# A change to a kernel

A Trainium2 kernel in Tile. Each change is traced through the code before it is run; then its result is given, and at the end why.

## The inputs

From the reference program:

~~~python
D_MODEL = 1024
BATCH = 1
SEQ = 1024
DEPTH = 1
DEC_BATCH = 8
DEC_SEQ = 8
PAST_LEN = 256
PAGE_SIZE = 128
D_RNN = D_MODEL
N_LRU_BLOCKS = 8
LRU_BLOCK = D_RNN // N_LRU_BLOCKS
LRU_CONV_W = 4
LRU_C = 8.0
N_HEADS = 8
HEAD_DIM = D_MODEL // (2 * N_HEADS)
V_DIM = 2 * HEAD_DIM
QK_WIDTH = N_HEADS * 2 * HEAD_DIM
V_WIDTH = N_HEADS * V_DIM
Q_BLOCK = 128
N_MEM = 256
MEM_HEADS = 4
MEM_HEAD_DIM = D_MODEL // MEM_HEADS
MEM_WIDTH = MEM_HEADS * MEM_HEAD_DIM
N_BRANCH = 3
D_FF = 3 * D_MODEL
FFN_CONV_W = 3
RMS_EPS = 1e-6
NEG_INF = -1e30
IN_SPLITS = (D_RNN, D_RNN, QK_WIDTH, QK_WIDTH, V_WIDTH, MEM_WIDTH, N_BRANCH * D_MODEL)
IN_WIDTH = sum(IN_SPLITS)
kernel_name = "hawk_diffattn_memxattn_convffn_step"
_first_inputs = setup_inputs
_narrow_inputs = setup_inputs
~~~

The reference program's inputs, by name, type and shape:

~~~text
x_prompt: float32 [1, 1024, 1024]
x_sample: float32 [8, 8, 1024]
mem_prompt: float32 [1, 256, 1024]
cache_k: float32 [1, 20, 128, 8, 2, 64]
cache_v: float32 [1, 20, 128, 8, 128]
page_table: int32 [8, 2]
cache_mem_k: float32 [1, 8, 256, 4, 256]
cache_mem_v: float32 [1, 8, 256, 4, 256]
state_lru_h: float32 [1, 8, 1024]
state_lru_conv: float32 [1, 8, 3, 1024]
state_ffn_conv: float32 [1, 8, 2, 6144]
g_pre_mix: float32 [1, 1024]
w_in: float32 [1, 1024, 9216]
w_lru_conv: float32 [1, 4, 1024]
b_lru_conv: float32 [1, 1024]
w_rg_a: float32 [1, 8, 128, 128]
b_rg_a: float32 [1, 1024]
w_rg_i: float32 [1, 8, 128, 128]
b_rg_i: float32 [1, 1024]
lru_lambda: float32 [1, 1024]
lambda_q1: float32 [1, 64]
lambda_k1: float32 [1, 64]
lambda_q2: float32 [1, 64]
lambda_k2: float32 [1, 64]
g_subln: float32 [1, 128]
g_mem: float32 [1, 1024]
w_mem_kv: float32 [1, 1024, 2048]
w_br_lru: float32 [1, 1024, 1024]
w_br_attn: float32 [1, 1024, 1024]
w_br_mem: float32 [1, 1024, 1024]
w_out: float32 [1, 1024, 1024]
g_post_mix: float32 [1, 1024]
g_pre_ffn: float32 [1, 1024]
w_up: float32 [1, 1024, 6144]
w_ffn_conv: float32 [1, 3, 6144]
b_ffn_conv: float32 [1, 6144]
w_down: float32 [1, 3072, 1024]
g_post_ffn: float32 [1, 1024]
~~~

## The kernel

This version passes the check below. Parts that the changes do not touch are left out, as marked.

~~~python
from collections import deque
from contextlib import ExitStack
import concourse.bass as bass
import concourse.tile as tile
from concourse import mybir
from concourse._compat import with_exitstack
F32 = mybir.dt.float32
F32R = mybir.dt.float32r
I32 = mybir.dt.int32
AF = mybir.ActivationFunctionType
ALU = mybir.AluOpType
AX = mybir.AxisListType.X
D = 1024
NC = 8
TP = 1024
TS = 64
T = TP + TS
NB = 8
NH = 8
NMH = 4
NFF = 24
GROUPS = ((0, 384), (384, 384), (768, 320))
EPS = 1e-6
NEG = -1e30
LAM_INIT = 0.8 - 0.6 * 1.0
SLOT = 1088
NSLOT = 42
NFG = 4
PRAW = 3
PSP = 2
PRT = 2
LX2 = 3
LX1 = 0
OS = (2, 3, 4, 4, 4)
TB = 10
RA = (1.7, 0.9)
RV = (1.7, 0.9)
RC = (1.6, 1.4)
RG = (1.0, 2.0)
RH = (1.5, 1.5)
SUM = 3
BC = 5
NY1 = 1
AVL = 6
LT = 3
YT = 8
WD = 4
XD = 5
RU = (1.5, 2.0)
NYF = 4
RP = 1.0
OPA = 2
NP1 = 2
LAG0 = 3
RB = (1.0, 1.0)
NY2 = 1
RO = 1.5
MD = 2
RD = 2.0
RF = 0.5
@with_exitstack
def layer_step(ctx: ExitStack, tc: tile.TileContext, a: dict, outs: list):
    nc = tc.nc
    pe, act, dve, pool, sp = nc.tensor, nc.scalar, nc.vector, nc.gpsimd, nc.sync
    cpool = ctx.enter_context(tc.tile_pool(name="const", bufs=1))
    spool = ctx.enter_context(tc.tile_pool(name="slots", bufs=NSLOT))
    mpool = ctx.enter_context(tc.tile_pool(name="small", bufs=1))
    ppool = ctx.enter_context(tc.tile_pool(name="psum", bufs=8, space=bass.MemoryType.PSUM))
    dpool = ctx.enter_context(tc.tile_pool(name="dram", bufs=1, space=bass.MemoryType.DRAM))
    uid = [0]
    def nm(p):
        uid[0] += 1
        return f"{p}{uid[0]}"
    def slot(shape=(128, T), dt=F32, name="s"):
        n = 1
        for d in shape[1:]:
            n *= d
        assert n <= SLOT
        return spool.tile(list(shape), dt, tag="s", name=nm(name))
    def bank(shape=(128, 512)):
        return ppool.tile(list(shape), F32, tag="b", bufs=8, name=nm("ps"))
    def tmp(n, dt=F32, bufs=TB):
        return mpool.tile([128, 384], dt, tag="t384", bufs=bufs, name=nm("t"))
    def tiny(n, bufs=24):
        return mpool.tile([128, 8], F32, tag="tiny", bufs=bufs, name=nm("y"))
    def const(shape, dt=F32, name="c"):
        return cpool.tile(list(shape), dt, name=nm(name))
    def f(x):
        return x.bitcast(F32)
# ... lines 90 to 92 left out
    def later(fn, delay=1):
        later_q.append([delay, fn])
    lanes = (deque(), deque())
    side = lanes[0]
    def tick():
        for e in list(later_q):
            e[0] -= 1
        while later_q and later_q[0][0] < 0:
            later_q.popleft()[1]()
    def advance(lane):
        for gen in list(lane):
            try:
                tail = next(gen)
            except StopIteration:
                lane.remove(gen)
                continue
            if not tail:
                break
    credit = [0.0, 0.0]
    def pump(*rates, tk=True):
        if tk:
            tick()
        for i, r in enumerate(rates):
            credit[i] += r
            while credit[i] >= 1.0:
                credit[i] -= 1.0
                advance(lanes[i])
    def drain(which=(0, 1)):
        while any(lanes[i] for i in which):
            tick()
            for i in which:
                advance(lanes[i])
    last_mm = [None]
    def load(dst, src):
        ins = sp.dma_start(dst, src)
        if last_mm[0] is not None:
            tc.add_manual_dep(ins.ins, last_mm[0].ins.name,
                              mybir.DependencyInfo(mybir.DependencyClass.NoSync, mybir.DependencyReason.SCHED_ONLY),
                              reason="queue order")
    def split(src, hi, lo, on_lo=None):
        act.copy(hi, src)
        (on_lo or dve).tensor_tensor(lo, src, f(hi), ALU.subtract)
    def mm3(ps, lh, ll, rh, rl, start, stop):
        pe.matmul(ps, lhsT=lh, rhs=rh, start=start, stop=False)
        pe.matmul(ps, lhsT=lh, rhs=rl, start=False, stop=False)
        last_mm[0] = pe.matmul(ps, lhsT=ll, rhs=rh, start=False, stop=stop)
# ... lines 139 to 150 left out
    def cols(w, c0, width=128, k0=0, kn=8):
        return (w[k0 * 128:(k0 + kn) * 128, c0:c0 + width].rearrange("(k p) m -> p k m", p=128),
                [128, kn, width])
    class Stream:
        def __init__(self):
            self.specs = []
            self.raw = {}
            self.hl = {}
            self.i = 0
        def load(self, i):
            if i < len(self.specs) and i not in self.raw and i not in self.hl:
                src, shape = self.specs[i][1]
                t = slot(shape, F32, "wr")
                load(t, src)
                self.raw[i] = t
        def split(self, i):
            if i < len(self.specs) and i not in self.hl:
                self.load(i)
                t = self.raw.pop(i)
                shape = self.specs[i][1][1]
                hi = slot(shape, F32R, "wh")
                lo = slot(shape, F32R, "wl")
                (dve.tensor_copy if i == 1 else act.copy)(hi, t)
                eng = dve if self.specs[i][0][0] in ("mkv", "o") and i % 2 else pool
                eng.tensor_tensor(lo, t, f(hi), ALU.subtract)
                self.hl[i] = (hi, lo)
        def get(self, key):
            i = self.i
            assert self.specs[i][0] == key, (self.specs[i][0], key)
            self.split(i)
            self.i += 1
            return self.hl.pop(i)
        def ahead(self, raw=2, sp_=1, end=None):
            n = raw + sp_ if end is None else max(0, min(raw + sp_, end - self.i))
            for j in range(min(sp_, n)):
                self.split(self.i + j)
            for j in range(sp_, n):
                self.load(self.i + j)
    W = Stream()
    w_in = a["w_in"][0]
# ... lines 191 to 193 left out
    OFF = dict(x=0, y=D, q=2 * D, k=3 * D, v=4 * D, c=5 * D, g=6 * D)
    def add(key, spec):
        W.specs.append((key, spec))
    for p in range(8):
        for kb in range(2):
            add(("mkv", p, kb), cols(w_mkv, p * 256, 256, kb * 4, 4))
    for c in range(NC):
        add(("y", c), cols(w_in, OFF["y"] + c * 128))
        add(("x", c), cols(w_in, OFF["x"] + c * 128))
    def add_br(b, wname, lag):
        for j in range(NC + lag):
            if j < NC:
                add(("g", b, j), cols(w_in, OFF["g"] + b * D + j * 128))
            if j >= lag:
                add(("b", b, j - lag), cols(a[wname][0], (j - lag) * 128))
    LAG = 2
    LRU_LAG = 3
    add_br(0, "w_br_lru", LAG0)
    for hp in range(4):
        for h in (2 * hp, 2 * hp + 1):
            add(("q", h), cols(w_in, OFF["q"] + h * 128))
            add(("k", h), cols(w_in, OFF["k"] + h * 128))
            if h % 2 == 0:
                for kb in range(2):
                    add(("v", hp, kb), cols(w_in, OFF["v"] + hp * 256, 256, kb * 4, 4))
    for c in range(NC):
        add(("c", c), cols(w_in, OFF["c"] + c * 128))
    add_br(1, "w_br_attn", NC)
    add_br(2, "w_br_mem", LAG)
    O_START = len(W.specs)
    for k in range(NC):
        add(("o", k), cols(a["w_out"][0], 0, D, k, 1))
    NG = NFF // NFG
# ... lines 227 to 232 left out
    PV = {}
    NPV = [0, 0]
    small = deque()
    def put_small(n):
        for _ in range(n):
            if small:
                sp.dma_start(*small.popleft())
    for i, keys in enumerate((("g_mem", "g_pre_mix"),
                              ("b_lru_conv", "w_lru_conv", "b_rg_a", "b_rg_i", "lru_lambda", "g_post_mix",
                               "g_pre_ffn", "g_post_ffn", "g_subln"))):
        for key in keys:
# ... lines 244 to 256 left out
    for i, key in enumerate(("lambda_q1", "lambda_k1", "lambda_q2", "lambda_k2")):
        small.append((lrow[:, i, :], a[key].to_broadcast([128, 64])))
    strow = slot([32, 1024], name="strow")
    small.append((strow[0:8, :], a["state_lru_h"].rearrange("o b d -> (o b) d")))
# ... lines 261 to 270 left out
    tiles = [(t, 128) for t in range(8)] + [(8, 64)]
    gtiles = (tiles[0:3], tiles[3:6], tiles[6:9])
    xin = {}
    def load_x(gi):
        for t, n in gtiles[gi]:
            x = slot([128, D], name="xt")
            src = a["x_prompt"][0, t * 128:(t + 1) * 128, :] if t < 8 else \
                a["x_sample"].rearrange("b t d -> (b t) d")
            sp.dma_start(x[:n], src)
            xin[t] = x
            put_small(2)
# ... lines 282 to 289 left out
    def tok_rstd(t, n, ss_col):
        junk = slot([128, D], name="junk")
        act.activation(out=junk[:n], in_=t[:n], func=AF.Square, accum_out=ss_col)
        v = tiny(1)
        pool.tensor_scalar(out=v[:n, 0:1], in0=ss_col, scalar1=1.0 / D, scalar2=EPS, op0=ALU.mult, op1=ALU.add)
        r = tiny(1)
        pool.tensor_tensor(r[:n, 0:1], v[:n, 0:1], mhalf[:n, 0:1], ALU.pow)
        return r
    def bcast_cols(parts):
        ps = bank()
        o = 0
        for ap, n in parts:
            pe.transpose(ps[:, o:o + n], in_=ap.to_broadcast([n, 128]), identity=ident[:n, :n])
            o += n
        return ps, o
    pv = [const([128, 16], name="pv0"), const([128, NPV[1]], name="pv1")]
    def put_params(i):
        ps = bank()
        n = NPV[i]
        pe.transpose(ps[:, 0:n], in_=rows[i][0:n, :], identity=ident[:n, :n])
        act.copy(pv[i], ps[:, 0:n])
    def P(key, c=0):
        i, o = PV[key]
        return pv[i][:, o + c:o + c + 1]
# ... lines 314 to 387 left out
        ps, _ = bcast_cols(rr)
# ... lines 389 to 402 left out
    def dense(wh, wl, ah, al, g, nk=8, rate=()):
        g0, gn = GROUPS[g]
        ps = bank()
        for k in range(nk):
            if k == nk // 2:
                pump(*[r / 2 for r in rate], tk=False)
            mm3(ps[:, 0:gn], wh(k), wl(k), ah[k][:, g0:g0 + gn], al[k][:, g0:g0 + gn], k == 0, k == nk - 1)
        return ps
    def unit(key, evac, ah=hh, al=hl, gs=(0, 1, 2), rate=(1.0,), raw=2, w=None):
        wh, wl = w or W.get(key)
        for n, g in enumerate(gs):
            ps = dense(lambda k: wh[:, k, :], lambda k: wl[:, k, :], ah, al, g, rate=rate)
            evac(g, ps)
            if n == 0:
                W.ahead(raw)
            pump(*[r / 2 for r in rate])
    def units(keys, evacs, ah, al, seq, rate=(1.0,), between=None):
        ws = [W.get(k) for k in keys]
        for n, gs in enumerate(seq):
            if n:
                between(n)
            for (wh, wl), evac in zip(ws, evacs):
                for g in gs:
                    ps = dense(lambda k: wh[:, k, :], lambda k: wl[:, k, :], ah, al, g)
                    evac(g, ps)
                    pump(*rate)
        W.ahead(1)
    mk_d = [dpool.tile([128, 2, 256], F32, name=f"mkd{h}") for h in range(NMH)]
    mv_d = [dpool.tile([128, 2, 256], F32, name=f"mvd{h}") for h in range(NMH)]
    def mem_tail(p, kv):
        ps = bank([128, 2, 256])
        for dc in range(2):
            for t in range(2):
                pe.transpose(ps[:, dc, t * 128:(t + 1) * 128], in_=kv[:, t, dc * 128:(dc + 1) * 128], identity=ident)
        kt = slot([128, 2, 256], name="mkt")
        act.copy(kt, ps)
        act.dma_start(mk_d[p], kt)
# ... lines 440 to 476 left out
    def finish():
        drain()
        for e in list(later_q):
            e[1]()
        later_q.clear()
# ... lines 482 to 489 left out
    XP = 3 + TP
# ... lines 491 to 494 left out
    def spad(hist):
        return mpool.tile([128, NB, 11], F32, tag="spad", bufs=6, name=nm("sp"))[:, :, 0:8 + hist]
    def evac_pad(pad, sv, hist, g, ps):
        g0, gn = GROUPS[g]
        n = min(gn, TP - g0)
        act.copy(pad[:, hist + g0:hist + g0 + n], ps[:, 0:n])
        if g == 2:
            act.copy(sv[:, :, hist:], ps[:, n:n + TS].rearrange("p (b t) -> p b t", b=NB))
    def s3(x):
        return x[:, TP:T].rearrange("p (b t) -> p b t", b=NB)
    def conv(pad, sv, hist, out, wcol, bcol, g0=0, g1=T):
        n = min(g1, TP)
        for j in range(hist + 1):
            for o, i in ((out[:, g0:n], pad[:, j + g0:j + n]), (s3(out), sv[:, :, j:j + 8]))[:2 if g1 == T else 1]:
                if j == 0:
                    dve.tensor_scalar(out=o, in0=i, scalar1=wcol(0), scalar2=bcol, op0=ALU.mult, op1=ALU.add)
                else:
                    dve.scalar_tensor_tensor(out=o, in0=i, scalar=wcol(j), in1=o, op0=ALU.mult, op1=ALU.add)
    def conv_steps(pad, sv, hist, out, wcol, bcol):
        for j in range(hist + 1):
            for o, i in ((out[:, 0:TP], pad[:, j:j + TP]), (s3(out), sv[:, :, j:j + 8])):
                if j == 0:
                    act.activation(out=o, in_=i, func=AF.Identity, scale=wcol(0), bias=bcol)
                else:
                    dve.scalar_tensor_tensor(out=o, in0=i, scalar=wcol(j), in1=o, op0=ALU.mult, op1=ALU.add)
            yield
# ... lines 521 to 530 left out
        for _ in range(LRU_LAG):
# ... lines 532 to 573 left out
        for half in range(2):
# ... lines 575 to 578 left out
        def put():
            sp.dma_start(o_lhp[0, 0:1, :], o[0:1, :])
            sp.dma_start(o_lhs[0], o[1:9, :])
            sp.dma_start(o_lcp[0, 0], o[9:12, :])
            sp.dma_start(o_lcs.rearrange("o b j d -> (o b j) d"), o[12:36, :])
# ... lines 584 to 587 left out
        def evac_y(g, ps, y=y):
            g0, gn = GROUPS[g]
            act.activation(out=y[:, g0:g0 + gn], in_=ps[:, 0:gn], func=AF.Gelu_apprx_tanh)
# ... lines 591 to 600 left out
    ms_d = [[dpool.tile([128, T], F32, name=f"msd{b}_{j}") for j in range(NC)] for b in range(2)]
    mh = [None] * NC
    ml = [None] * NC
    def branch(b, loader, rate, on_m, lag=LAG):
        sig = {}
        sig_d = [dpool.tile([128, T], F32, name=f"sgd{b}_{j}") for j in range(NC)] if lag > 4 else None
        bh = [None] * NC
        bl = [None] * NC
        for j in range(NC + lag):
            if j < NC:
                s = slot(name="sig")
                def evac_g(g, ps, s=s):
                    g0, gn = GROUPS[g]
                    act.activation(out=s[:, g0:g0 + gn], in_=ps[:, 0:gn], func=AF.Sigmoid)
                if j == 0:
                    side.append(loader(bh, bl))
                unit(("g", b, j), evac_g, rate=rate, raw=1 if j < lag or b else 2)
                if sig_d:
                    later(lambda j=j, s=s: sp.dma_start(sig_d[j], s))
                else:
                    sig[j] = s
            if j == lag - 1:
                drain()
            if j >= lag:
                jj = j - lag
                if sig_d:
                    s = slot(name="sig")
                    load(s, sig_d[jj])
                else:
                    s = sig.pop(jj)
                if b > 0:
                    mi = slot(name="mi")
                    load(mi, ms_d[b - 1][jj])
                def evac_b(g, ps, s=s):
                    g0, gn = GROUPS[g]
                    dve.tensor_tensor(s[:, g0:g0 + gn], s[:, g0:g0 + gn], ps[:, 0:gn], ALU.mult)
                    if b > 0:
                        dve.tensor_tensor(s[:, g0:g0 + gn], s[:, g0:g0 + gn], mi[:, g0:g0 + gn], ALU.add)
                unit(("b", b, jj), evac_b, ah=bh, al=bl, rate=rate, raw=1 if b else 2)
                on_m(jj, s)
    def spill_m(b):
        return lambda j, s: later(lambda: sp.dma_start(ms_d[b][j], s))
    def split_tile(src):
        hi = slot((128, T), F32R, "bh")
        lo = slot((128, T), F32R, "bl")
        split(src, hi, lo)
        return hi, lo
    def load_lru(bh, bl):
        for c in range(NC):
            while br[c] is None:
                yield True
            t = br[c]
            br[c] = None
            bh[c], bl[c] = split_tile(t)
            yield True
    branch(0, load_lru, RB, spill_m(0), LAG0)
    br_d = [[dpool.tile([128, T], F32, name=f"brd{b}_{h}") for h in range(NH)] for b in range(2)]
# ... lines 658 to 662 left out
    QK = {}
    VV = {}
    QKS = slot([128, 2, NH, TS], name="QKS")
    vs_d = [dpool.tile([TS, 256], F32, name=f"vsd{i}") for i in range(NH // 2)]
    def put_br(b, c, cs, src):
        def go():
            sp.dma_start(br_d[b][c][:, cs], src)
            done[b][c] += cs.stop - cs.start
        later(go)
    def load_br(b):
        def gen(bh, bl):
            raw = {}
            for c in range(NC + 1):
                if c < NC:
                    while done[b][c] < T:
                        yield True
                    raw[c] = slot(name="brl")
                    load(raw[c], br_d[b][c])
                    yield True
                if c:
                    bh[c - 1], bl[c - 1] = split_tile(raw.pop(c - 1))
                    yield True
        return gen
# ... lines 686 to 722 left out
    def subln_sums(sq, n):
        ps = bank()
        nt = (n + 127) // 128
        for i in range(nt):
            m = min(128, n - i * 128)
            pe.matmul(ps[0:m, i:i + 1], lhsT=sq[:, i * 128:i * 128 + m], rhs=ones[:, 0:1], start=True, stop=True)
        return ps
    def rstd_of(ps, n, count):
        nt = (n + 127) // 128
        v = tiny(nt)
        r = tiny(nt)
        full = n // 128
        pieces = ([(128, 0, full)] if full else []) + ([(n - full * 128, full, nt)] if nt > full else [])
        for m, i0, i1 in pieces:
            dve.tensor_scalar(out=v[0:m, i0:i1], in0=ps[0:m, i0:i1], scalar1=1.0 / count, scalar2=EPS,
                              op0=ALU.mult, op1=ALU.add)
            pool.tensor_tensor(r[0:m, i0:i1], v[0:m, i0:i1], mhalf[0:m, i0:i1], ALU.pow)
        return [(r[0:min(128, n - i * 128), i:i + 1], min(128, n - i * 128)) for i in range(nt)]
    def attn(h):
# ... lines 742 to 744 left out
        at = {}
        sums = {}
        for t in range(7 + AVL + BC):
# ... lines 748 to 791 left out
            if t < 8:
                qt = t
                L = 128 * (qt + 1)
# ... lines 795 to 859 left out
    def load_pages(h, bg, which):
        src = a["cache_k" if which == 0 else "cache_v"][0]
        t = slot([128, 4, 2, 128], name="pg")
        for b in range(4):
            for pg in range(2):
                i = 2 * (4 * bg + b) + pg
                if i not in regs:
                    regs[i] = sp.value_load(pt_sb[0:1, i:i + 1], min_val=0, max_val=src.shape[0] - 1)
                s_ = src[bass.DynSlice(regs[i], 1), :, h]
                load(t[:, b, pg, :], s_.rearrange("o t c d -> (o t) (c d)") if which == 0
                             else s_.rearrange("o t d -> (o t) d"))
        return t
    def sattn(h):
        sq = mpool.tile([128, NB, 32], F32, tag="sq", bufs=2, name=nm("sq"))
        vs = mpool.tile([TS, 128], F32, tag="vs", bufs=2, name=nm("vs"))
# ... lines 875 to 879 left out
        K, V, KT, PR, AT, OS = {}, {}, {}, {}, {}, {}
        ost = mpool.tile([128, TS], F32, tag="ost", bufs=2, name=nm("ost"))
        def trans(bg):
            k = K.pop(bg)
            kt = slot([128, 4, 256], name="kT")
            for i in range(2):
                ps = bank([128, 2, 256])
                for b in range(2):
                    for pg in range(2):
                        pe.transpose(ps[:, b, pg * 128:(pg + 1) * 128], in_=k[:, 2 * i + b, pg, :], identity=ident)
                (act.copy if i else dve.tensor_copy)(kt[:, 2 * i:2 * i + 2, :], ps)
            KT[bg] = kt
# ... lines 892 to 909 left out
        def weights(bg):
            pr, db = PR.pop(bg)
            ps = bank()
            for pg in range(2):
                pe.matmul(ps[:, pg * 128:(pg + 1) * 128], lhsT=pr[:, pg * 128:(pg + 1) * 128], rhs=db[:, 0:128],
                          start=True, stop=True)
            pe.matmul(ps[0:64, 256:384], lhsT=pr[:, 256:320], rhs=db[:, 0:128], start=True, stop=True)
            at = tmp(384)
            act.copy(at[:, 0:256], ps[:, 0:256])
            act.copy(at[0:64, 256:384], ps[0:64, 256:384])
            AT[bg] = at
# ... lines 921 to 937 left out
        def out(bg):
            ps = bank()
            pe.transpose(ps[:, 0:128], in_=OS.pop(bg)[:, 0:128], identity=ident)
            dve.tensor_scalar(out=ost[:, bg * 32:(bg + 1) * 32].rearrange("p (b q) -> p b q", b=4),
                              in0=ps[:, 0:128].rearrange("p (b x) -> p b x", b=4)[:, :, 0:8],
                              scalar1=gsub, scalar2=None, op0=ALU.mult)
# ... lines 944 to 971 left out
    for hp in range(4):
        for h in (2 * hp, 2 * hp + 1):
            qq = [slot([128, TP], F32R, "qq") for _ in range(2)]
            ql = [slot([128, TP], F32R, "ql") for _ in range(2)]
            HALF = (slice(0, 64), slice(64, 128))
            def evac_q(g, ps):
                g0, gn = GROUPS[g]
                n = min(gn, TP - g0)
                cs = slice(g0, g0 + n)
                for c in range(2):
                    own, other = HALF[c], HALF[1 - c]
                    act.copy(qq[c][own, cs], ps[own, 0:n])
                    dve.tensor_tensor(ql[c][own, cs], ps[own, 0:n], f(qq[c][own, cs]), ALU.subtract)
                    pool.tensor_copy(qq[c][other, cs], qq[c][own, cs])
                    pool.tensor_copy(ql[c][other, cs], ql[c][own, cs])
                if g == 2:
                    act.copy(QKS[:, 0, h, :], ps[:, n:n + TS])
            def k_out(h, g, kt):
# ... lines 990 to 999 left out
                def put():
                    sp.dma_start(kp_v[g0:g0 + nt * 128, h * 128:(h + 1) * 128].rearrange("(i p) m -> p i m", p=128),
                                 ko[:, 0:nt * 128].rearrange("p (i m) -> p i m", m=128))
                    if g == 2:
                        sp.dma_start(ks_v[:, h * 128:(h + 1) * 128], ko[0:TS, nt * 128:(nt + 1) * 128])
                later(put)
            def evac_k(g, ps):
                g0, gn = GROUPS[g]
                n = min(gn, TP - g0)
                kt = tmp(gn)
                act.copy(kt[:, 0:gn], ps[:, 0:gn])
                for c in range(2):
                    own, other = HALF[c], HALF[1 - c]
                    pool.tensor_copy(kk[c][own, g0:g0 + n], kt[own, 0:n])
                    dve.tensor_tensor(kk[c][other, g0:g0 + n], kt[own, 0:n], f(kk[c][own, g0:g0 + n]), ALU.subtract)
                if g == 2:
                    pool.tensor_copy(QKS[:, 1, h, :], kt[:, n:n + TS])
                later(lambda h=h: k_out(h, g, kt))
# ... lines 1018 to 1022 left out
            if h % 2 == 0:
                v_chunks(hp)
            lanes[1].append(sattn(h))
    MQ = {}
    MSQ = {}
# ... lines 1028 to 1031 left out
    def load_mkv(hm):
        t = slot([128, 2, 512], name="mraw")
        load(t[:, 0, :], mk_d[hm].rearrange("p a b -> p (a b)"))
        load(t[:, 1, :], mv_d[hm].rearrange("p a b -> p (a b)"))
        mraws[hm] = t
    def mem_attn(hm):
        q = [MQ.pop(2 * hm + i) for i in range(2)]
        mkh = slot([128, 2, 2, 256], F32R, "mkvh")
        mkl = slot([128, 2, 2, 256], F32R, "mkvl")
        split(mraws.pop(hm).rearrange("p x (a b) -> p x a b", a=2), mkh, mkl, pool)
        yield False
        yield False
# ... lines 1044 to 1046 left out
        for t in range(8):
            if 4 <= t:
# ... lines 1049 to 1058 left out
                if p % 2 == 1:
                    for vc in range(2):
                        put_br(1, 2 * hm + vc, slice((p - 1) * 256, (p + 1) * 256), om[:, vc, :])
            if 2 <= t < 6:
                p = t - 2
# ... lines 1064 to 1069 left out
                tl = slot([128, 2, 256], F32R, "ptl")
                split(ps, th, tl)
                pts[p] = (th, tl)
            if t < 4:
# ... lines 1074 to 1091 left out
    def smem(hm):
        q = MSQ[hm // 2][:, hm % 2]
        K, V, KT, PR, PT, OS = {}, {}, {}, {}, {}, {}
        ost = mpool.tile([128, 2, TS], F32, tag="ost2", bufs=2, name=nm("ost"))
        def load_m(bg, src):
            ts_ = [slot([128, 2, 2, 256], name="mpg") for _ in range(2)]
            for i in range(2):
                for b in range(2):
                    load(ts_[i][:, b], src[4 * bg + 2 * i + b, :, hm, :].rearrange("(g p) d -> p g d", p=128))
            return ts_
        def trans(bg):
            k = K.pop(bg)
            kt = [slot([128, 4, 256], name="mkT") for _ in range(2)]
            for i in range(2):
                for dc in range(2):
                    ps = bank([128, 2, 256])
                    for b in range(2):
                        for pg in range(2):
                            pe.transpose(ps[:, b, pg * 128:(pg + 1) * 128], in_=k[i][:, b, pg, dc * 128:(dc + 1) * 128],
                                         identity=ident)
                    (act.copy if dc else dve.tensor_copy)(kt[dc][:, 2 * i:2 * i + 2, :], ps)
            KT[bg] = kt
# ... lines 1114 to 1129 left out
        def weights(bg):
            pr = PR.pop(bg)
            ps = bank([128, 2, 128])
            for k in range(2):
                pe.transpose(ps[:, k, :], in_=pr[:, k * 128:(k + 1) * 128], identity=ident)
            pt = tmp(256)
            act.copy(pt[:, 0:256], ps.rearrange("p a b -> p (a b)"))
            PT[bg] = pt
        def values(bg):
            pt = PT.pop(bg)
            v = V.pop(bg)
            ps = bank()
            for pg in range(2):
                for b in range(4):
                    pe.matmul(ps[32 * b:32 * b + 32, 0:256], lhsT=pt[:, pg * 128 + 32 * b:pg * 128 + 32 * b + 32],
                              rhs=v[b // 2][:, b % 2, pg, :], start=(pg == 0), stop=(pg == 1))
            os_ = tmp(256)
            dve.tensor_copy(os_[:, 0:256], ps[:, 0:256])
            OS[bg] = os_
        def out(bg):
            ps = bank([128, 2, 128])
            os_ = OS.pop(bg)
            for vc in range(2):
                pe.transpose(ps[:, vc, :], in_=os_[:, vc * 128:(vc + 1) * 128], identity=ident)
            for vc in range(2):
                act.copy(ost[:, vc, bg * 32:(bg + 1) * 32].rearrange("p (b q) -> p b q", b=4),
                         ps[:, vc, :].rearrange("p (b x) -> p b x", b=4)[:, :, 0:8])
# ... lines 1157 to 1165 left out
        for vc in range(2):
            put_br(1, 2 * hm + vc, slice(TP, T), ost[:, vc, :])
    for c in range(NC):
        qh, ql = slot([128, TP], F32R, "cqh"), slot([128, TP], F32R, "cql")
        if c % 2 == 0:
            load_mkv(c // 2)
        def evac_c(g, ps):
            g0, gn = GROUPS[g]
            n = min(gn, TP - g0)
            split(ps[:, 0:n], qh[:, g0:g0 + n], ql[:, g0:g0 + n])
            if g == 2:
                act.copy(MSQ[c // 4][:, (c // 2) % 2, c % 2, :, 0:8], ps[:, n:n + TS].rearrange("p (b q) -> p b q", b=NB))
        unit(("c", c), evac_c, rate=RC, raw=1)
        MQ[c] = (qh, ql)
        if c % 2 == 1:
            side.append(mem_attn(c // 2))
            lanes[1].append(smem(c // 2))
    branch(1, load_br(0), RG, spill_m(1), NC)
    ms2 = dpool.tile([D, T], F32, name="ms2")
    ms2_v = ms2.rearrange("(k p) t -> p k t", p=128)
    G0, G1, G2 = (slice(g0, g0 + gn) for g0, gn in GROUPS)
    ORDER = (0, 3, 1, 4, 2, 5, 6, 7, 8)
    NTOK = [n for t, n in tiles]
    mt = {}
    def m_slots(t):
        mt[t] = (slot([128, NC, 128], F32R, "mh"), slot([128, NC, 128], F32R, "ml"))
    def m_load(t):
        n = NTOK[t]
        m_slots(t)
        load(f(mt[t][1])[:, :, 0:n], ms2_v[:, :, t * 128:t * 128 + n])
    def m_split(t):
        n = NTOK[t]
        hi, lo = mt[t]
        split(f(lo)[:, :, 0:n], hi[:, :, 0:n], lo[:, :, 0:n])
    def final_m(j, s):
        def store():
            sp.dma_start(ms2[j * 128:(j + 1) * 128, :], s)
        later(store) if j < NC - 1 else store()
        for t in ORDER[0:MD]:
            if j == 0:
                m_slots(t)
            hi, lo = mt[t]
            c = slice(t * 128, (t + 1) * 128)
            split(s[:, c], hi[:, j, :], lo[:, j, :])
        if j >= 4:
            for k in range(*((0, 1), (1, 2), (2, 3), (3, 4))[j - 4]):
                W.split(O_START + k)
        if j == 5:
            xrow(ORDER[0])
            sp.dma_start(gB, a["g_post_mix"].to_broadcast([128, D]))
    xrows = {}
    def xrow(t):
        n = NTOK[t]
        xrows[t] = slot([128, D], name="xr")
        load(xrows[t][0:n], a["x_prompt"][0, t * 128:t * 128 + n, :] if t < 8 else a["x_sample"].rearrange("b t d -> (b t) d"))
    gB = slot([128, D], name="gB")
    branch(2, load_br(1), RH, final_m)
    x2_d = dpool.tile([T, D], F32, name="x2d")
    ssq = {}
    def add_sq(key, src, gn):
        sq = tmp(gn)
        act.activation(out=sq[:, 0:gn], in_=src, func=AF.Square)
        if key not in ssq:
            ssq[key] = sq
        else:
            dve.tensor_tensor(ssq[key][:, 0:gn], ssq[key][:, 0:gn], sq[:, 0:gn], ALU.add)
    opt = {}
    h2x = [None] * NC
    h2 = []
    h2_n = [0]
    def opslot(name, p):
        if (name, p) not in opt:
            opt[name, p] = slot((128, T), F32R, "bop")
        return opt[name, p]
    def osplit(name, p, src, eng=None):
        x = opslot(name, p)
        split(src, x[:, G0], x[:, G1], eng)
    def tok_norm(ss, n):
        v = tiny(2)
        dve.tensor_tensor(v[0:n, 0:1], ss[0:n, 0:1], ss[0:n, 1:2], ALU.add)
        dve.tensor_scalar(out=v[0:n, 0:1], in0=v[0:n, 0:1], scalar1=1.0 / D, scalar2=EPS, op0=ALU.mult, op1=ALU.add)
        pool.tensor_tensor(v[0:n, 1:2], v[0:n, 0:1], mhalf[0:n, 0:1], ALU.pow)
        return v[0:n, 1:2]
    def post_mix(t, pss):
        n = NTOK[t]
        x = xrows.pop(t)
        y = slot([128, D], name="oy")
        half = [slice(512 * i, 512 * i + 512) for i in range(2)]
        ss = tiny(4)
        for i in range(2):
            act.activation(out=y[0:n, half[i]], in_=pss[i][0:n], func=AF.Square, accum_out=ss[0:n, i:i + 1])
        r = tok_norm(ss, n)
        yield False
        for i in range(2):
            dve.scalar_tensor_tensor(out=y[0:n, half[i]], in0=pss[i][0:n], scalar=r, in1=gB[0:n, half[i]],
                                     op0=ALU.mult, op1=ALU.mult)
        dve.tensor_tensor(x[0:n], x[0:n], y[0:n], ALU.add)
        ss2 = tiny(4)
        for i in range(2):
            act.activation(out=y[0:n, half[i]], in_=x[0:n, half[i]], func=AF.Square, accum_out=ss2[0:n, i:i + 1])
        r2 = tok_norm(ss2, n)
        yield False
        act.activation(out=y[0:n], in_=x[0:n], func=AF.Copy, scale=r2)
        load(x2_d[t * 128:t * 128 + n, :], x[0:n])
        yield False
        yield False
        for i in range(2):
            ps = bank([128, 4, 128])
            for q in range(4):
                pe.transpose(ps[:, q, 0:n], in_=y[0:n, i * 512 + q * 128:i * 512 + (q + 1) * 128], identity=ident[0:n, 0:n])
            for q in range(4):
                j = 4 * i + q
                o = h2[j][:, t * 128:t * 128 + n]
                if q % 2:
                    act.activation(out=o, in_=ps[:, q, 0:n], func=AF.Copy, scale=P("g_pre_ffn", j))
                else:
                    dve.tensor_scalar(out=o, in0=ps[:, q, 0:n], scalar1=P("g_pre_ffn", j), scalar2=None, op0=ALU.mult)
            yield False
        h2_n[0] += 1
    def put_ops():
        def b(kb, half, p):
            return h2[4 * kb + p][:, (G0, G1)[half]]
        while h2_n[0] < 6:
            yield True
        for kb in range(2):
            for p in range(4):
                osplit(("B11", "B21")[kb], p, b(kb, 0, p))
                yield False
        ts_ = []
        for p in range(4):
            dve.tensor_tensor(b(0, 0, p), b(0, 1, p), b(0, 0, p), ALU.subtract)
            t = tmp(384)[:, 0:384]
            dve.tensor_tensor(t, b(1, 1, p), b(0, 0, p), ALU.subtract)
            dve.tensor_tensor(b(0, 1, p), b(1, 1, p), b(0, 1, p), ALU.subtract)
            dve.tensor_tensor(b(1, 0, p), t, b(1, 0, p), ALU.subtract)
            ts_.append(t)
            yield False
        for p in range(4):
            osplit("T2", p, ts_[p])
        for name, kb, half in (("T3", 0, 1), ("T1", 0, 0), ("T4", 1, 0), ("B22", 1, 1)):
            yield False
            for p in range(4):
                osplit(name, p, b(kb, half, p))
        yield False
        while h2_n[0] < 9:
            yield True
        for j in range(NC):
            hi = opslot("B21" if j >= 4 else "B11", j % 4)[:, G2]
            lo = opslot("T2" if j >= 4 else "T1", j % 4)[:, G2]
            h2x[j] = (hi, lo)
            split(h2[j][:, G2], hi, lo)
            if j % 2:
                yield False
    def dense_x(wh, wl, xs, gn, nk, ps=None, first=True, last=True):
        ps = ps or bank()
        for k in range(nk):
            mm3(ps[:, 0:gn], wh(k), wl(k), *xs(k), first and k == 0, last and k == nk - 1)
        return ps
    sfc = a["state_ffn_conv"].rearrange("o b j d -> (o b j) d")
    fcs_v = o_fcs.rearrange("o b j d -> (o b j) d")
# ... lines 1326 to 1328 left out
    FS = {}
    FO = {}
    FW = NFG * 128
# ... lines 1332 to 1334 left out
    ff_d = [dpool.tile([128, T], F32, name=f"ffd{j}") for j in range(NFF)]
    def load_fs(j):
        t = tmp(256)
        sp.dma_start(t[0:16, 0:256].rearrange("p (s c) -> p s c", s=2), sfc_v[:, :, j * 128:(j + 1) * 128])
        def put():
            ps = bank()
            for s in range(2):
                pe.transpose(ps[:, s * 16:(s + 1) * 16], in_=t[0:16, s * 128:(s + 1) * 128], identity=ident[:16, :16])
            FS[j] = mpool.tile([128, 2, 16], F32, tag="fs", bufs=6, name=nm("fs"))
            act.copy(FS[j], ps[:, 0:32].rearrange("p (s r) -> p s r", s=2))
        return put
    def put_fo(j, fo):
        ft = tmp(256)
        ps = bank()
        for s in range(2):
            pe.transpose(ps[0:18, s * 128:(s + 1) * 128], in_=fo[:, s, :], identity=ident)
        act.copy(ft[0:18, 0:256], ps[0:18, 0:256])
        def put():
            x = ft[:, 0:256].rearrange("p (s c) -> p s c", s=2)
            sp.dma_start(fcp_v[:, :, j * 128:(j + 1) * 128], x[0:2])
            sp.dma_start(fco_v[:, :, j * 128:(j + 1) * 128], x[2:18])
        later(put)
    def ffn_tail(j, pads):
        fo = mpool.tile([128, 2, 18], F32, tag="fo", bufs=6, name=nm("fo"))
# ... lines 1359 to 1372 left out
        dve.tensor_tensor(v, c, v, ALU.mult)
        later(lambda: sp.dma_start(ff_d[j], v))
        yield False
        put_fo(j, fo)
        yield False
    def pads_of(j, s):
        pad = slot([128, 2 + TP], name="up")
        sv = spad(2)
        pool.memset(pad[:, 0:2], 0.0)
        pool.tensor_copy(sv[:, :, 0:2], FS[j][:, s, :].rearrange("p (b j) -> p b j", b=NB))
        return pad, sv
    xtl, ytl, sct, ptl = {}, {}, {}, {}
    def pieces(g):
        g0, gn = GROUPS[g]
        return [(i, min(128, gn - i * 128)) for i in range((gn + 127) // 128)]
    def put_tok(g, src, half, dst, eng):
        for i, n in pieces(g):
            ps = bank([128, 4, 128])
            for q in range(4):
                pe.transpose(ps[0:n, q, :], in_=src(4 * half + q)[:, i * 128:i * 128 + n], identity=ident)
            if dst is None:
                ptl[g, i] = ps
            else:
                eng(dst[g, i][0:n, half * 512:(half + 1) * 512], ps[0:n].rearrange("p a b -> p (a b)"))
    def tail_x(g):
        g0, gn = GROUPS[g]
        for i, n in pieces(g):
            xtl[g, i] = slot([128, D], name="xtl")
            load(xtl[g, i][0:n], x2_d[g0 + i * 128:g0 + i * 128 + n, :])
    def tail_evac(g, m, o):
        gn = GROUPS[g][1]
        sct[m] = tmp(gn)
        dve.tensor_scalar(out=sct[m][:, 0:gn], in0=o, scalar1=P("g_post_ffn", m), scalar2=None, op0=ALU.mult)
        if m == 5:
            for i, n in pieces(g):
                ytl[g, i] = slot([128, D], name="ytl")
            put_tok(g, lambda j: sct[j], 0, ytl, act.copy)
    def tail_out(g, src):
        g0, gn = GROUPS[g]
        if g != 2:
            for _ in range(NYF):
                yield False
        put_tok(g, lambda j: src[j], 1, None, None)
        rr = rstd_of(subln_sums(ssq.pop(("f", g)), gn), gn, D)
        for i, n in pieces(g):
            r = rr[i][0]
            y, x = ytl[g, i], xtl[g, i]
            for half in (1, 0):
                c = slice(half * 512, half * 512 + 512)
                yh = ptl[g, i][0:n].rearrange("p a b -> p (a b)") if half else y[0:n, c]
                dve.scalar_tensor_tensor(out=y[0:n, c], in0=yh, scalar=r, in1=x[0:n, c], op0=ALU.mult, op1=ALU.add)
            t0 = g0 + i * 128
            dst = o_yp[0, t0:t0 + n, :] if t0 < TP else o_ys.rearrange("b t d -> (b t) d")
            sp.dma_start(dst, y[0:n])
        yield False
    def ff_prep(fg):
        ks = range(fg * NFG, (fg + 1) * NFG)
        for k in ks:
            ffl[k] = slot((128, T), F32R, "ffl")
        cuts = [slice(g0, g0 + gn) for g0, gn in GROUPS] if fg == 0 else [slice(0, T)]
        for cut in cuts:
            for k in ks:
                load(f(ffl[k])[:, cut], ff_d[k][:, cut])
                if len(cuts) == 1:
                    yield False
# ... lines 1438 to 1440 left out
        for cut in cuts:
            for k in ks:
                split(f(ffl[k])[:, cut], ffh[k][:, cut], ffl[k][:, cut])
                yield False
    items = [(j, n) for j in range(NP1) for n in ("A11", "A12")] + \
# ... lines 1446 to 1450 left out
    def raw_w(i):
        if i >= len(items):
            return
        j, n = items[i]
        key = j, n[-1] == "g"
        if key not in raws:
            raws[key] = []
            for s in range(2):
                src, shape = cols(w_up, s * 3 * D + j * 128)
                t = slot(shape, F32, "wr")
                load(t, src)
                raws[key].append(t)
        return raws[key]
    def prep_op(i):
        if i >= len(items) or i in wops:
            return
        j, n = items[i]
        gt, vl = (t.rearrange("p k m -> p (k m)") for t in raw_w(i))
        if n == "S2":
            sums_[j] = slot([128, 2, 512], name="ws")
        s1, s2 = (sums_[j][:, x] for x in range(2)) if j in sums_ else (None, None)
        lo_, hi_ = slice(0, 512), slice(512, 1024)
        if n == "S2":
            dve.tensor_tensor(s1, vl[:, lo_], vl[:, hi_], ALU.add)
            dve.tensor_tensor(s2, s1, gt[:, lo_], ALU.subtract)
        elif n == "S3":
            dve.tensor_tensor(gt[:, lo_], gt[:, lo_], vl[:, lo_], ALU.subtract)
        elif n == "S4":
            dve.tensor_tensor(gt[:, hi_], gt[:, hi_], s2, ALU.subtract)
        src = dict(A11=gt[:, lo_], A12=gt[:, hi_], A21=vl[:, lo_], A22=vl[:, hi_], S1=s1, S2=s2,
                   S3=gt[:, lo_], S4=gt[:, hi_])[n[0:3]]
        w = slot([128, 2, 4, 128], F32R, "wop")
        split(src, w[:, 0].rearrange("p k m -> p (k m)"), w[:, 1].rearrange("p k m -> p (k m)"), pool)
        wops[i] = w
        if n in ("S4", "A22g"):
            del raws[j, n[-1] == "g"]
        if n == "S4":
            del sums_[j]
    wo = [W.get(("o", k)) for k in range(NC)]
    h2 += [slot(name="h2") for _ in range(NC)]
    xrow(ORDER[1])
    for i, t in enumerate(ORDER):
        n = NTOK[t]
        if i + 1 >= MD and i + 1 < 9 and ORDER[i + 1] not in mt:
            m_load(ORDER[i + 1])
        if i + 2 >= MD and i + 2 < 9:
            m_load(ORDER[i + 2])
        hi, lo = mt.pop(t)
        pss = [bank() for _ in range(2)]
        for k in range(NC):
            wh, wl = wo[k]
            for c in range(2):
                o, cs = pss[c][0:n], slice(512 * c, 512 * c + 512)
                pe.matmul(o, lhsT=hi[:, k, 0:n], rhs=wh[:, 0, cs], start=(k == 0), stop=False)
                pe.matmul(o, lhsT=hi[:, k, 0:n], rhs=wl[:, 0, cs], start=False, stop=False)
                last_mm[0] = pe.matmul(o, lhsT=lo[:, k, 0:n], rhs=wh[:, 0, cs], start=False, stop=(k == NC - 1))
            if k == 2 and i + 2 < 9:
                xrow(ORDER[i + 2])
            if k == 3 and i + 1 >= MD and i + 1 < 9:
                m_split(ORDER[i + 1])
            if i == 8 and k == 0:
                raw_w(0)
                fsput = {q: load_fs(q) for q in range(NP1)}
            if k % 2:
                pump(RO, RO)
        lanes[0].append(post_mix(t, pss))
        if i == 5:
            lanes[1].append(put_ops())
    del wo, hi, lo
    prep_op(0)
    prep_op(1)
    blk = {}
    def piece(w, rhs, gn, ps, first, last):
        return dense_x(lambda k: w[:, 0, k, :], lambda k: w[:, 1, k, :], rhs, gn, 4, ps, first, last)
    def op_rhs(name):
        def rhs(k):
            x = opt[name, k]
            return x[:, G0], x[:, G1]
        return rhs
    def g2_rhs(half):
        return lambda k: h2x[4 * half + k]
    for j in range(NP1):
        fsput.pop(j)()
    def gates2(s):
        s["pg"] = s.get("pg") or pads_of(s["j"], 0)
        return s["pg"]
    def vals2(s):
        s["pv"] = s.get("pv") or pads_of(s["j"], 1)
        return s["pv"]
    for i, (j, n) in enumerate(items):
        if n == "S2" and j == 0:
            while ("B22", 3) not in opt:
                pump(1.0, 1.0)
        if n == "A11g" and j == 0:
            drain()
        if n == "A11":
            blk[j] = dict(j=j)
        s = blk[j]
        with_g = j >= NP1
        prep_op(i)
        w = wops.pop(i)
        if n == "A11":
# ... lines 1553 to 1555 left out
        elif n == "A12":
            ps = piece(w, op_rhs("B21"), 384, None, True, True)
            dve.tensor_tensor(gates2(s)[0][:, 2:2 + 384], s["p1"], ps[:, 0:384], ALU.add)
        elif n == "S2":
# ... lines 1560 to 1581 left out
        prep_op(i + OPA)
        if n in ("A11", "A12", "A22") and with_g:
            pump(RP, RP)
        if n[-1] == "g" or with_g and n[0] == "A":
            half = int(n[2]) - 1
            if n[1] == "1":
                if half == 0:
                    s["g"] = piece(w, g2_rhs(0), 320, None, True, False)
                else:
                    piece(w, g2_rhs(1), 320, s["g"], False, True)
                    evac_pad(*gates2(s), 2, 2, s.pop("g"))
            else:
                if half == 0:
                    s["v"] = piece(w, g2_rhs(0), 320, None, True, False)
                else:
                    piece(w, g2_rhs(1), 320, s["v"], False, True)
                    evac_pad(*vals2(s), 2, 2, s.pop("v"))
        if n == "A22g" or n == "S4" and with_g:
            side.append(ffn_tail(j, (s["pg"], s["pv"])))
            del blk[j]
        if n in ("A12", "A11g"):
            raw_w(next((q for q in range(i, len(items)) if items[q][0] != j or (items[q][1][-1] == "g") != (n[-1] == "g")),
                       len(items)))
        if n == "S3" and NP1 <= j + 1 < NFF:
            fsput[j + 1] = load_fs(j + 1)
        if n == "S4" and j + 1 in fsput:
            fsput.pop(j + 1)()
        if n == "A22" and j == NFF - 1:
            lanes[1].append(ff_prep(0))
            W.ahead(1, 1)
        pump(RP, RP)
    drain((1,))
    for fg in range(NG):
        if fg + 1 < NG:
            lanes[1].append(ff_prep(fg + 1))
        fh = [ffh.pop(fg * NFG + k) for k in range(NFG)]
        fl = [ffl.pop(fg * NFG + k) for k in range(NFG)]
        last = fg == NG - 1
        if last:
            W.ahead(1, WD)
            tail_x(0)
            tail_x(1)
        if fg == 0:
            acc = [slot(name="acc") for _ in range(NC)]
        for p in range(3 if last else 1):
            for m2 in range(4):
                wh, wl = W.get(("d", fg, p, m2))
                for i in range(2):
                    m = 2 * m2 + i
                    for g in ((p,) if last else (0, 1, 2)):
                        g0, gn = GROUPS[g]
# ... lines 1633 to 1638 left out
                            dve.tensor_tensor(o, o, ps[:, 0:gn], ALU.add)
                        if last:
                            add_sq(("f", g), o, gn)
                            tail_evac(g, m, o)
                        if i == 0 and g == (p if last else 0):
                            W.ahead()
                        pump(RD, RF)
            if last:
                side.append(tail_out(p, dict(sct)))
                if p == 0:
                    tail_x(2)
        if not last:
            drain((1,))
    finish()
_OUTS = [((1, 1024, 1024), 'float32'), ((8, 8, 1024), 'float32'),
         ((1, 1, 1024, 8, 2, 64), 'float32'), ((1, 1, 1024, 8, 128), 'float32'),
         ((1, 1, 256, 4, 256), 'float32'), ((1, 1, 256, 4, 256), 'float32'),
         ((1, 1, 1024), 'float32'), ((1, 1, 3, 1024), 'float32'), ((1, 1, 2, 6144), 'float32'),
         ((1, 8, 8, 8, 2, 64), 'float32'), ((1, 8, 8, 8, 128), 'float32'),
         ((1, 8, 1024), 'float32'), ((1, 8, 3, 1024), 'float32'), ((1, 8, 2, 6144), 'float32')]
_INS = ['x_prompt', 'x_sample', 'mem_prompt', 'cache_k', 'cache_v', 'page_table', 'cache_mem_k', 'cache_mem_v',
        'state_lru_h', 'state_lru_conv', 'state_ffn_conv',
        'g_pre_mix', 'w_in', 'w_lru_conv', 'b_lru_conv', 'w_rg_a', 'b_rg_a', 'w_rg_i', 'b_rg_i', 'lru_lambda',
        'lambda_q1', 'lambda_k1', 'lambda_q2', 'lambda_k2', 'g_subln', 'g_mem', 'w_mem_kv',
        'w_br_lru', 'w_br_attn', 'w_br_mem', 'w_out', 'g_post_mix',
        'g_pre_ffn', 'w_up', 'w_ffn_conv', 'b_ffn_conv', 'w_down', 'g_post_ffn']
def kernel(**inputs):
# ... lines 1666 to 1672 left out
    for name in _INS:
        arr = _np.ascontiguousarray(inputs[name])
        arrays[f"in_{name}_dram"] = arr
        args[name] = nc.dram_tensor(f"in_{name}_dram", arr.shape, _mybir.dt.from_np(arr.dtype), kind="ExternalInput").ap()
    for i, (shape, dtype) in enumerate(_OUTS):
        dt = _mybir.dt.from_np(_np.dtype(dtype))
        outs.append(nc.dram_tensor(f"out_{i}_dram", shape, dt, kind="ExternalOutput").ap())
# ... lines 1680 to 1684 left out
~~~

## The check

Each version is built for the chip and then run in the instruction-level simulator with its race detector on. The run must end, and the outputs must be finite and agree with the reference within bounds. A version can fail by a data race, a semaphore race, a deadlock, NaN or inf, wrong values, a read of memory that it has not written, or a refusal by the build. The simulator fills memory that was never written with NaN and refuses most reads of bytes that still belong to an earlier tile. Tile gives a tile its slot at its first write; tiles of one tag take their slots in the order in which the code first writes them, while other ready work may be reordered; a deadlock over slots is found when the kernel is built.

## Change 1, to the kernel above

~~~diff
--- before.py
+++ after.py
@@ -56,6 +56,7 @@
 NY2 = 1
 RO = 1.5
 MD = 2
+YTR = 3
 RD = 2.0
 RF = 0.5
 @with_exitstack
@@ -1201,24 +1202,28 @@
         def store():
             sp.dma_start(ms2[j * 128:(j + 1) * 128, :], s)
         later(store) if j < NC - 1 else store()
-        for t in ORDER[0:MD]:
-            if j == 0:
-                m_slots(t)
-            hi, lo = mt[t]
-            c = slice(t * 128, (t + 1) * 128)
-            split(s[:, c], hi[:, j, :], lo[:, j, :])
-        if j >= 4:
-            for k in range(*((0, 1), (1, 2), (2, 3), (3, 4))[j - 4]):
+        if j >= 5:
+            for t in ORDER[0:MD]:
+                c = slice(t * 128, (t + 1) * 128)
+                if j == 5:
+                    m_slots(t)
+                    load(f(mt[t][1])[:, 0:5, :], ms2_v[:, 0:5, c])
+                hi, lo = mt[t]
+                if j == 7:
+                    split(f(lo)[:, 0:5, :], hi[:, 0:5, :], lo[:, 0:5, :])
+                split(s[:, c], hi[:, j, :], lo[:, j, :])
+            for k in (2 * (j - 5), 2 * (j - 5) + 1):
                 W.split(O_START + k)
         if j == 5:
+            gBx.append(slot([128, D], name="gB"))
+            sp.dma_start(gBx[0], a["g_post_mix"].to_broadcast([128, D]))
             xrow(ORDER[0])
-            sp.dma_start(gB, a["g_post_mix"].to_broadcast([128, D]))
     xrows = {}
     def xrow(t):
         n = NTOK[t]
         xrows[t] = slot([128, D], name="xr")
         load(xrows[t][0:n], a["x_prompt"][0, t * 128:t * 128 + n, :] if t < 8 else a["x_sample"].rearrange("b t d -> (b t) d"))
-    gB = slot([128, D], name="gB")
+    gBx = []
     branch(2, load_br(1), RH, final_m)
     x2_d = dpool.tile([T, D], F32, name="x2d")
     ssq = {}
@@ -1232,10 +1237,12 @@
     opt = {}
     h2x = [None] * NC
     h2 = []
+    h2g = []
     h2_n = [0]
+    o_done = []
     def opslot(name, p):
         if (name, p) not in opt:
-            opt[name, p] = slot((128, T), F32R, "bop")
+            opt[name, p] = slot((128, T), F32R, f"bop_{name}_{p}_")
         return opt[name, p]
     def osplit(name, p, src, eng=None):
         x = opslot(name, p)
@@ -1257,7 +1264,7 @@
         r = tok_norm(ss, n)
         yield False
         for i in range(2):
-            dve.scalar_tensor_tensor(out=y[0:n, half[i]], in0=pss[i][0:n], scalar=r, in1=gB[0:n, half[i]],
+            dve.scalar_tensor_tensor(out=y[0:n, half[i]], in0=pss[i][0:n], scalar=r, in1=gBx[0][0:n, half[i]],
                                      op0=ALU.mult, op1=ALU.mult)
         dve.tensor_tensor(x[0:n], x[0:n], y[0:n], ALU.add)
         ss2 = tiny(4)
@@ -1267,15 +1274,15 @@
         yield False
         act.activation(out=y[0:n], in_=x[0:n], func=AF.Copy, scale=r2)
         load(x2_d[t * 128:t * 128 + n, :], x[0:n])
-        yield False
-        yield False
+        for _ in range(YTR):
+            yield True
         for i in range(2):
             ps = bank([128, 4, 128])
             for q in range(4):
                 pe.transpose(ps[:, q, 0:n], in_=y[0:n, i * 512 + q * 128:i * 512 + (q + 1) * 128], identity=ident[0:n, 0:n])
             for q in range(4):
                 j = 4 * i + q
-                o = h2[j][:, t * 128:t * 128 + n]
+                o = h2[j][:, t * 128:t * 128 + n] if t < 6 else h2g[j][:, (t - 6) * 128:(t - 6) * 128 + n]
                 if q % 2:
                     act.activation(out=o, in_=ps[:, q, 0:n], func=AF.Copy, scale=P("g_pre_ffn", j))
                 else:
@@ -1288,6 +1295,8 @@
         while h2_n[0] < 6:
             yield True
         for kb in range(2):
+            while kb and not o_done:
+                yield True
             for p in range(4):
                 osplit(("B11", "B21")[kb], p, b(kb, 0, p))
                 yield False
@@ -1313,7 +1322,7 @@
             hi = opslot("B21" if j >= 4 else "B11", j % 4)[:, G2]
             lo = opslot("T2" if j >= 4 else "T1", j % 4)[:, G2]
             h2x[j] = (hi, lo)
-            split(h2[j][:, G2], hi, lo)
+            split(h2g[j], hi, lo)
             if j % 2:
                 yield False
     def dense_x(wh, wl, xs, gn, nk, ps=None, first=True, last=True):
@@ -1488,6 +1497,9 @@
             del sums_[j]
     wo = [W.get(("o", k)) for k in range(NC)]
     h2 += [slot(name="h2") for _ in range(NC)]
+    for _ in range(3):
+        x = slot(name="h2g")
+        h2g += [x[:, 320 * q:320 * q + 320] for q in range(3)]
     xrow(ORDER[1])
     for i, t in enumerate(ORDER):
         n = NTOK[t]
@@ -1510,13 +1522,15 @@
                 m_split(ORDER[i + 1])
             if i == 8 and k == 0:
                 raw_w(0)
+                lanes[1].append(put_ops())
                 fsput = {q: load_fs(q) for q in range(NP1)}
             if k % 2:
                 pump(RO, RO)
         lanes[0].append(post_mix(t, pss))
-        if i == 5:
-            lanes[1].append(put_ops())
     del wo, hi, lo
+    o_done.append(1)
+    while ("B21", 3) not in opt:
+        pump(1.0 if h2_n[0] < 6 else 0.0, 1.0)
     prep_op(0)
     prep_op(1)
     blk = {}
@@ -1540,7 +1554,7 @@
     for i, (j, n) in enumerate(items):
         if n == "S2" and j == 0:
             while ("B22", 3) not in opt:
-                pump(1.0, 1.0)
+                pump(0.0, 1.0)
         if n == "A11g" and j == 0:
             drain()
         if n == "A11":
@@ -1620,7 +1634,6 @@
         if last:
             W.ahead(1, WD)
             tail_x(0)
-            tail_x(1)
         if fg == 0:
             acc = [slot(name="acc") for _ in range(NC)]
         for p in range(3 if last else 1):
@@ -1645,8 +1658,8 @@
                         pump(RD, RF)
             if last:
                 side.append(tail_out(p, dict(sct)))
-                if p == 0:
-                    tail_x(2)
+                if p < 2:
+                    tail_x(p + 1)
         if not last:
             drain((1,))
     finish()
~~~

### Trace

1. Hunks in order.
 - `YTR = 3`: a Python count.
 - `final_m`: tiles t=0,3 are no longer split at every j. At j=5 rows 0..4 are loaded from `ms2`, and at j=7 they are split. `W.split` takes two `o` weights at each of j=5,6,7. `gB` becomes `gBx[0]`. Tag "s".
 - New lists `h2g`, `o_done`; the `bop` name string changes.
 - `post_mix`: reads `gBx[0]`; three `yield True` replace two `yield False`; t>=6 writes `h2g`.
 - `put_ops`: B21 waits for `o_done`; the last group reads `h2g[j]`.
 - `h2g`: three slots, cut into 320-column views.
 - `put_ops` is appended at i=8, k=0; a new pump loop waits for B21; the S2 loop pumps lane 1 only.
 - `tail_x(1)` and `tail_x(2)` each move one pass later.

2. `load(f(mt[t][1])[:, 0:5, :], ms2_v[:, 0:5, c])` at j=5: are rows 0..4 of `ms2` written by then? Stores go through `later(store)` with delay 1, emitted at the second tick. `final_m(4)` runs at loop j=6; loop j=7 first runs unit `("g", 2, 7)`, whose three groups each end in a ticking `pump`. Store 4 is therefore emitted before `final_m(5)`, and stores 0..3 earlier. `ms2` is a tile of `dpool`, so the DMA write and read are tracked and the load waits on completion, which matters because the Trainium skill's DMA page says one queue does not order two DMAs.

3. Coverage of `hi`, `lo` for t=0,3: j=5 writes index 5, j=6 index 6, j=7 indices 0:5 and 7. All eight k are written before `pe.matmul(o, lhsT=hi[:, k, 0:n]...`. Shapes are [128,5,128] on both sides. The in-place split reads `f(lo)`, writes `hi`, then writes `lo` from `src - hi`: DVE overwrites exactly the elements it reads, at identical addresses, and ACT's read precedes it through `hi`. `mt[t]` exists from j=5, before `hi, lo = mt[t]`.

4. `W.split(O_START + k)` covers k=0,1 / 2,3 / 4,5. `ahead` after `("b",2,7)` finds O0 and O1 in `hl`. `W.get` then splits 6 and 7 itself.
 Slots at j=6 in trace order: bh/bl 16, sig 2, b7 pair 2, mt 4, gB and xr 2, o pairs 8, raw 1, so 35 of 42. At j=7 bh/bl have had their last read before O4 and O5 arrive.

5. `gBx[0]`: appended and loaded at j=5 inside `branch(2, ...)`; `gBx = []` stands before that call. First read is `post_mix` at i=1, after the DMA writes all 128 rows.

6. `h2g`: 3 × 320 = 960 <= 1088, nine views, eight used. t=6 gives 0:128, t=7 128:256, t=8 256:320. So `split(h2g[j], hi, lo)` has 320 columns, equal to G2, all written once `h2_n` is 9. ORDER's first six entries are t 0..5, so `h2_n >= 6` means exactly columns 0:768 of `h2`, which G0 and G1 cover.

7. Lane timing: 4 pumps of 1.5 give 6 advances per i. post_mix(0): st1, st2, st3 with three True yields, block 0 fall in i=1; block 1 and the stop fall in i=2. Steady state: the generator appended after i-2 finishes at advance 4 of i. At i=7 the sixth finishes and `h2_n` = 6. At i=8 `put_ops` therefore runs B11 in four advances, then parks on `while kb and not o_done`.

8. Can the new loops hang? After `o_done.append(1)`, `while ("B21", 3) not in opt` pumps lane 1 at 1.0; `h2_n` is 7, so lane 0 rests, and four advances create B21. In the S2 loop, `pump(0.0, 1.0)`: T2, T3, T1, T4, B22 all come before `while h2_n[0] < 9`, so lane 0 is not needed. `h2x` is finished by `drain()` at A11g of j=0, which advances both lanes.

9. Slots at i=8: wo 16, mt 2, gB 1, xr 2, oy 2, h2 8, h2g 3, raw 2, B11 4: 40 of 42. B21 comes after the last wo read, so 16 are released.

10. Slots in the S2 loop (items 0..3 have pumped the t=7 tail and t=8 through st2, releasing gB). The item list is partly left out; the printed names suggest raws 4, ws 1, wop 2, gate pads 2. After T4: bop 24, h2[4..7] 4, h2g 3, xr and oy 2, those 9: 42. B22 p=0 would be a 43rd. Does it close a cycle? The xr of t=8 is released by st3's ACT copy and its x2 store, needing no new slot, and the S2 product's `wop` likewise ends with a matmul on existing operands. Both can be scheduled ahead. The earlier form kept all eight `h2` until the G2 splits, hence 45 on this count without xr/oy, through the same kind of release. Pressure falls here, so no cycle follows.

11. Does `put_ops` overwriting `h2` in place collide with the late t=7,8 copies? They now write `h2g`, a different tile. `h2x` writes G2 of B11, B21, T1, T2, while the products read G0 and G1; Tile tracks any overlap.

12. PSUM: `pss` of t=8 (2 banks) survives until st2 at item 3's pump; products A11, A12 and the transposes of t=7 need few of the remaining 6. Lines of the A11 evacuation are left out. Its `ts_` take four "t384" buffers of 10, in the same number as before.

13. Tail: `tail_out(0)` reads `xtl` from `tail_x(0)`, issued before the passes. `tail_x(1)` is issued after p=0 and `tail_out(1)` appended after p=1; `tail_x(2)` after p=1 and `tail_out(2)` after p=2. Each load precedes its reader, and fewer `xtl` slots are live at once than before.

14. Weighing: the riskiest new access is the read of `ms2` rows 0..4 at j=5. It closes by `later(store)` having ticked out during unit g7, with `ms2` tracked as a tile. The remaining doubt is slot pressure at B22, which has a release route. A pass is expected.

Verdict before the run: it passes the check (chance of passing: 87 in 100).

### Result

The version passed the check. It also gave the right result on a Trainium2 chip.

## Why change 1 passed

A near version deadlocked:

~~~text
DeadlockException: Deadlock detected!
Tile bop2955_18808 (needed by I-18809, InstTensorCopy from kernel.py::134) is waiting for a slot of tag 's' of pool 'slots' (bufs=42); all of that tag's slots are held by bop2891_18506, bop2894_18539, bop2895_18542, bop2898_18567, bop2899_18584, bop2900_18587, bop2901_18590, bop2902_18593, bop2937_18754, bop2938_18757, bop2939_18760, bop2940_18763, bop2941_18766, bop2942_18769, bop2943_18772, bop2944_18775, bop2945_18778, bop2946_18781, bop2947_18784, bop2948_18787, bop2949_18790, bop2950_18793, bop2951_18796, bop2952_18799, bop2953_18802, bop2954_18805, h22789_17769, h22790_17770, h22791_1777 [cut]
[cut]
~~~

From that version to this one:

~~~diff
--- before.py
+++ after.py
@@ -1238,8 +1238,10 @@
     h2x = [None] * NC
     h2 = []
+    h2g = []
     h2_n = [0]
+    o_done = []
     def opslot(name, p):
         if (name, p) not in opt:
-            opt[name, p] = slot((128, T), F32R, "bop")
+            opt[name, p] = slot((128, T), F32R, f"bop_{name}_{p}_")
         return opt[name, p]
     def osplit(name, p, src, eng=None):
@@ -1281,5 +1283,5 @@
             for q in range(4):
                 j = 4 * i + q
-                o = h2[j][:, t * 128:t * 128 + n]
+                o = h2[j][:, t * 128:t * 128 + n] if t < 6 else h2g[j][:, (t - 6) * 128:(t - 6) * 128 + n]
                 if q % 2:
                     act.activation(out=o, in_=ps[:, q, 0:n], func=AF.Copy, scale=P("g_pre_ffn", j))
@@ -1294,4 +1296,6 @@
             yield True
         for kb in range(2):
+            while kb and not o_done:
+                yield True
             for p in range(4):
                 osplit(("B11", "B21")[kb], p, b(kb, 0, p))
@@ -1319,5 +1323,5 @@
             lo = opslot("T2" if j >= 4 else "T1", j % 4)[:, G2]
             h2x[j] = (hi, lo)
-            split(h2[j][:, G2], hi, lo)
+            split(h2g[j], hi, lo)
             if j % 2:
                 yield False
@@ -1494,4 +1498,7 @@
     wo = [W.get(("o", k)) for k in range(NC)]
     h2 += [slot(name="h2") for _ in range(NC)]
+    for _ in range(3):
+        x = slot(name="h2g")
+        h2g += [x[:, 320 * q:320 * q + 320] for q in range(3)]
     xrow(ORDER[1])
     for i, t in enumerate(ORDER):
@@ -1522,4 +1529,5 @@
         lanes[0].append(post_mix(t, pss))
     del wo, hi, lo
+    o_done.append(1)
     while ("B21", 3) not in opt:
         pump(1.0 if h2_n[0] < 6 else 0.0, 1.0)
~~~

The riskiest place is tag "s" (`NSLOT = 42`) at the B22 splits. This version needs 7 × 4 = 28 `bop` slots. Columns of t >= 6 go to `h2g`, so `split(h2g[j], hi, lo)` no longer reads `h2`. Then `h2[0..3]` has its last reader in the T3 and T1 splits, and each `h2[4+p]` in its own B22 split. From B22's first split on, `bop`, `h2` and `h2g` together hold 25+4+3 = 32 and grow no further, since each B22 split frees one slot.

In the near version `split(h2[j][:, G2], hi, lo)` kept all eight `h2` alive past B22: 28+8 = 36. Its message shows 26 `bop` tiles held, so the waiting `bop2955_18808` is the 27th, B22 p=2, with `h2` tiles among the holders.

Why the later G2 splits could not run is likely this: `pump(0.0, 1.0)` puts the transposes of t=8 after later products, whose PSUM banks come first and whose `wop` tiles queue behind B22 for slots. The message is cut, so the remaining holders are unseen.

The rule, that a tag's slots go in code order and a wait nobody can release is a deadlock, comes from the stated Tile rule and the message.

The trace in hindsight. Step 10 decided it: slot pressure at B22. Its sums recount: 24+4+3+9+2 = 42, and 28+8+9 = 45. What is weak is its claim that the earlier form got by "through the same kind of release": that form's S2 loop was `pump(1.0, 1.0)` and also advanced lane 0, while the loop in this version and in the near version is `pump(0.0, 1.0)`. With all eight `h2` kept, the near version found no release and deadlocked at 42. "Pressure falls here, so no cycle follows" therefore does not follow from a lower sum alone. It rested on the freeing of `h2[0..3]`, which the sum takes in by listing only `h2[4..7]`, but the trace does not name the T3 and T1 splits as the last readers that free them. Its 9 other slots rest on a partly omitted item list; the message leaves 42 − 26 − 8 = 8 if all eight `h2` are held. Step 12 rests on omitted A11 lines. Steps 2, 7 and 9 recount correctly. The pass settles the B22 doubt; the bank-order explanation is not run.

To carry over. When a change moves part of a long-lived tile into another tile of a full tag, find each tile's last reader, and check whether that reader depends on work that itself waits behind the blocked allocation.
